# Splitting the off-diagonal inverse products of two tiles over both PSUM partition halves, with a separate evacuation per tile

A Trainium2 kernel in raw Bass, reviewed for correctness before it was run.

## The reference

~~~python
import math
import jax, jax.numpy as jnp
from jax import lax
import numpy as np
D_MODEL = 2048
BATCH = 1
SEQ = 512
DEPTH = 2
N_MIXERS = 4
MIX_WIDTH = D_MODEL
GROUP_WIDTH = MIX_WIDTH // N_MIXERS
HEAD_DIM = 128
N_HEADS = GROUP_WIDTH // HEAD_DIM
GLA_DK = HEAD_DIM // 2
GLA_DV = HEAD_DIM
GLA_RANK = 16
GLA_GATE_NORM = 16.0
GLA_CHUNK = 64
SWA_KV_HEADS = N_HEADS // 2
SWA_WINDOW = 128
DIFF_DQK = HEAD_DIM // 2
DIFF_BLOCK = 128
GDN_CONV = 4
GDN_CHUNK = 64
NORM_EPS = 1e-6
PROJ_SIZES = (
    N_HEADS * GLA_DK, N_HEADS * GLA_DK, N_HEADS * GLA_DV, GLA_RANK, GROUP_WIDTH,
    N_HEADS * HEAD_DIM, SWA_KV_HEADS * HEAD_DIM, SWA_KV_HEADS * HEAD_DIM, GROUP_WIDTH,
    N_HEADS * 2 * DIFF_DQK, N_HEADS * 2 * DIFF_DQK, N_HEADS * HEAD_DIM, GROUP_WIDTH,
    3 * GROUP_WIDTH, N_HEADS, N_HEADS, GROUP_WIDTH,
)
PROJ_WIDTH = 7192
kernel_name = "hybrid_parallel_heads_gla_swa_diff_gdn"
def rms_norm(x, g):
    xf = x.astype(jnp.float32)
    y = xf * lax.rsqrt(jnp.mean(xf * xf, axis=-1, keepdims=True) + NORM_EPS)
    return (y * g.astype(jnp.float32)).astype(x.dtype)
def l2_norm(x):
    return x * lax.rsqrt(jnp.sum(x * x, axis=-1, keepdims=True) + NORM_EPS)
def alibi_slopes():
    n = 2 * N_HEADS
    s = jnp.asarray(2.0 ** (-8.0 * np.arange(1, n + 1) / n), dtype=jnp.float32)
    return s[0::2], s[1::2]
def causal_conv(x, w):
    K, C = w.shape
    return lax.conv_general_dilated(x, w[:, None, :], window_strides=(1,), padding=[(K - 1, 0)],
                                    dimension_numbers=('NWC', 'WIO', 'NWC'), feature_group_count=C)
def gla_mixer(q, k, v, lr, w_lr2, b_lr2, norm_g):
    dt = q.dtype
    Bn, T, _ = q.shape
    C = GLA_CHUNK
    N = T // C
    g = jax.nn.log_sigmoid((lr @ w_lr2 + b_lr2).astype(jnp.float32)) / GLA_GATE_NORM
    def ch(t, d):
        return t.astype(jnp.float32).reshape(Bn, N, C, N_HEADS, d).transpose(0, 3, 1, 2, 4)
    qc = ch(q, GLA_DK) * GLA_DK ** -0.5
    kc = ch(k, GLA_DK)
    vc = ch(v, GLA_DV)
    b = jnp.cumsum(ch(g, GLA_DK), axis=3)
    b_last = b[:, :, :, -1:, :]
    q_dec = qc * jnp.exp(b)
    k_inv = kc * jnp.exp(-b)
    causal = jnp.tril(jnp.ones((C, C), dtype=bool))
    a = jnp.where(causal, jnp.einsum('bhncd,bhnsd->bhncs', q_dec, k_inv), 0.0)
    o_intra = jnp.einsum('bhncs,bhnsv->bhncv', a, vc)
    u = jnp.einsum('bhncd,bhncv->bhndv', kc * jnp.exp(b_last - b), vc)
    decay = jnp.exp(b_last[:, :, :, 0, :])
    def step(S, inp):
        u_n, d_n = inp
        return d_n[..., None] * S + u_n, S
    S0 = jnp.zeros((Bn, N_HEADS, GLA_DK, GLA_DV), jnp.float32)
    _, S_prev = lax.scan(step, S0, (jnp.moveaxis(u, 2, 0), jnp.moveaxis(decay, 2, 0)))
    o_inter = jnp.einsum('bhncd,nbhdv->bhncv', q_dec, S_prev)
    o = rms_norm(o_intra + o_inter, norm_g)
    return o.transpose(0, 2, 3, 1, 4).reshape(Bn, T, N_HEADS * GLA_DV).astype(dt)
def swa_mixer(q, k, v, q_g, k_g, sinks, slopes):
    dt = q.dtype
    Bn, T, _ = q.shape
    W = SWA_WINDOW
    N = T // W
    G = SWA_KV_HEADS
    R = N_HEADS // G
    d = HEAD_DIM
    q = rms_norm(q.astype(jnp.float32).reshape(Bn, N, W, G, R, d), q_g).transpose(0, 3, 4, 1, 2, 5)
    k = rms_norm(k.astype(jnp.float32).reshape(Bn, N, W, G, d), k_g).transpose(0, 3, 1, 2, 4)
    v = v.astype(jnp.float32).reshape(Bn, N, W, G, d).transpose(0, 3, 1, 2, 4)
    def band(t):
        prev = jnp.pad(t, ((0, 0), (0, 0), (1, 0), (0, 0), (0, 0)))[:, :, :-1]
        return jnp.concatenate([prev, t], axis=3)
    kb, vb = band(k), band(v)
    s = jnp.einsum('bgrnid,bgnjd->bgrnij', q, kb) * d ** -0.5
    i = jnp.arange(W)[:, None]
    j = jnp.arange(2 * W)[None, :]
    dist = i + W - j
    key_pos = jnp.arange(N)[:, None, None] * W + j[None] - W
    valid = (dist >= 0) & (dist < W) & (key_pos >= 0)
    m_h = slopes.reshape(G, R, 1, 1, 1)
    s = jnp.where(valid, s - m_h * dist.astype(jnp.float32), -jnp.inf)
    sink = sinks.astype(jnp.float32).reshape(1, G, R, 1, 1, 1)
    mx = jnp.maximum(jnp.max(s, axis=-1, keepdims=True), sink)
    p = jnp.exp(s - mx)
    p = p / (jnp.sum(p, axis=-1, keepdims=True) + jnp.exp(sink - mx))
    o = jnp.einsum('bgrnij,bgnjd->bgrnid', p, vb)
    return o.transpose(0, 3, 4, 1, 2, 5).reshape(Bn, T, N_HEADS * d).astype(dt)
def diff_mixer(q, k, v, q_g, k_g, lam, subln_g, slopes, lambda_init):
    dt = q.dtype
    Bn, T, _ = q.shape
    H = N_HEADS
    dq = DIFF_DQK
    BLK = DIFF_BLOCK
    N = T // BLK
    q = rms_norm(q.astype(jnp.float32).reshape(Bn, T, H, 2, dq), q_g).transpose(0, 2, 3, 1, 4) * dq ** -0.5
    k = rms_norm(k.astype(jnp.float32).reshape(Bn, T, H, 2, dq), k_g).transpose(0, 2, 3, 1, 4)
    v = v.astype(jnp.float32).reshape(Bn, T, H, HEAD_DIM).transpose(0, 2, 1, 3)
    lam = lam.astype(jnp.float32)
    lam_full = jnp.exp(jnp.sum(lam[0] * lam[1])) - jnp.exp(jnp.sum(lam[2] * lam[3])) + lambda_init
    qb = jnp.moveaxis(q.reshape(Bn, H, 2, N, BLK, dq), 3, 0)
    key_pos = jnp.arange(T)
    m_h = slopes.reshape(1, H, 1, 1, 1)
    def block(args):
        q_blk, n = args
        s = jnp.einsum('bhmid,bhmjd->bhmij', q_blk, k)
        dist = (n * BLK + jnp.arange(BLK))[:, None] - key_pos[None, :]
        s = jnp.where(dist >= 0, s - m_h * dist.astype(jnp.float32), -jnp.inf)
        p = jax.nn.softmax(s, axis=-1)
        w = p[:, :, 0] - lam_full * p[:, :, 1]
        return jnp.einsum('bhij,bhjd->bhid', w, v)
    o = lax.map(block, (qb, jnp.arange(N)))
    o = rms_norm(o, subln_g) * (1.0 - lambda_init)
    o = jnp.moveaxis(o, 0, 2).reshape(Bn, H, T, HEAD_DIM).transpose(0, 2, 1, 3)
    return o.reshape(Bn, T, H * HEAD_DIM).astype(dt)
def gdn_mixer(qkv, beta_raw, a_raw, conv_w, A_log, dt_bias, norm_g):
    dt = qkv.dtype
    Bn, T, _ = qkv.shape
    H = N_HEADS
    d = HEAD_DIM
    C = GDN_CHUNK
    N = T // C
    qkv = jax.nn.silu(causal_conv(qkv, conv_w)).astype(jnp.float32)
    q, k, v = jnp.split(qkv, 3, axis=-1)
    def ch(t):
        return t.reshape(Bn, N, C, H, d).transpose(0, 3, 1, 2, 4)
    qc = l2_norm(ch(q)) * d ** -0.5
    kc = l2_norm(ch(k))
    vc = ch(v)
    beta = jax.nn.sigmoid(beta_raw.astype(jnp.float32)).reshape(Bn, N, C, H).transpose(0, 3, 1, 2)
    g = -jnp.exp(A_log.astype(jnp.float32)) * jax.nn.softplus(a_raw.astype(jnp.float32) + dt_bias.astype(jnp.float32))
    g = g.reshape(Bn, N, C, H).transpose(0, 3, 1, 2)
    dec = jnp.cumsum(g, axis=-1)
    tril = jnp.tril(jnp.ones((C, C), dtype=bool))
    strict = jnp.tril(jnp.ones((C, C), dtype=bool), -1)
    diff = dec[..., :, None] - dec[..., None, :]
    dmask = jnp.where(tril, jnp.exp(jnp.where(tril, diff, 0.0)), 0.0)
    kb = kc * beta[..., None]
    M = jnp.where(strict, jnp.einsum('bhncd,bhnsd->bhncs', kb, kc) * dmask, 0.0)
    eye = jnp.eye(C, dtype=jnp.float32)
    Tm = lax.linalg.triangular_solve(M + eye, jnp.broadcast_to(eye, M.shape), left_side=True,
                                     lower=True, unit_diagonal=True)
    u = jnp.einsum('bhncs,bhnsv->bhncv', Tm, vc * beta[..., None])
    w = jnp.einsum('bhncs,bhnsk->bhnck', Tm, kb * jnp.exp(dec)[..., None])
    qk = jnp.einsum('bhncd,bhnsd->bhncs', qc, kc) * dmask
    q_dec = qc * jnp.exp(dec)[..., None]
    k_end = kc * jnp.exp(dec[..., -1:] - dec)[..., None]
    d_last = jnp.exp(dec[..., -1])
    def step(S, inp):
        u_n, w_n, qd_n, qk_n, ke_n, dl_n = inp
        v_new = u_n - jnp.einsum('bhck,bhkv->bhcv', w_n, S)
        o_n = jnp.einsum('bhck,bhkv->bhcv', qd_n, S) + jnp.einsum('bhcs,bhsv->bhcv', qk_n, v_new)
        S = S * dl_n[..., None, None] + jnp.einsum('bhck,bhcv->bhkv', ke_n, v_new)
        return S, o_n
    S0 = jnp.zeros((Bn, H, d, d), jnp.float32)
    xs = (jnp.moveaxis(u, 2, 0), jnp.moveaxis(w, 2, 0), jnp.moveaxis(q_dec, 2, 0),
          jnp.moveaxis(qk, 2, 0), jnp.moveaxis(k_end, 2, 0), jnp.moveaxis(d_last, 2, 0))
    _, o = lax.scan(step, S0, xs)
    o = rms_norm(o, norm_g)
    return o.transpose(1, 0, 3, 2, 4).reshape(Bn, T, H * d).astype(dt)
def hybrid_layer(x, norm_g, w_in, w_out, gla_w_lr2, gla_b_lr2, gla_norm_g, swa_q_norm_g, swa_k_norm_g,
                 swa_sinks, diff_q_norm_g, diff_k_norm_g, diff_lambda, diff_subln_g, gdn_conv_w, gdn_A_log,
                 gdn_dt_bias, gdn_norm_g, lambda_init):
    h = rms_norm(x, norm_g)
    p = jnp.einsum('btd,dp->btp', h, w_in)
    offs = np.cumsum(np.array(PROJ_SIZES))[:-1].tolist()
    (aq, ak, av, alr, az, bq, bk, bv, bz, cq, ck, cv, cz, dqkv, dbeta, da, dz) = jnp.split(p, offs, axis=-1)
    slopes_b, slopes_c = alibi_slopes()
    ya = gla_mixer(aq, ak, av, alr, gla_w_lr2, gla_b_lr2, gla_norm_g) * jax.nn.silu(az)
    yb = swa_mixer(bq, bk, bv, swa_q_norm_g, swa_k_norm_g, swa_sinks, slopes_b) * jax.nn.silu(bz)
    yc = diff_mixer(cq, ck, cv, diff_q_norm_g, diff_k_norm_g, diff_lambda, diff_subln_g, slopes_c,
                    lambda_init) * jax.nn.silu(cz)
    yd = gdn_mixer(dqkv, dbeta, da, gdn_conv_w, gdn_A_log, gdn_dt_bias, gdn_norm_g) * jax.nn.silu(dz)
    y = jnp.concatenate([ya, yb, yc, yd], axis=-1)
    return x + jnp.einsum('btm,md->btd', y, w_out)
def setup_inputs(seed: int = 0) -> dict:
    key = jax.random.key(seed)
    ks = jax.random.split(key, 20)
    f32 = jnp.float32
    nrm = lambda k, shape: jax.random.normal(k, shape, f32)
    dt = jnp.exp(jax.random.uniform(ks[17], (DEPTH, N_HEADS), f32) * (math.log(0.1) - math.log(0.001)) + math.log(0.001))
    return {
        'x': nrm(ks[0], (BATCH, SEQ, D_MODEL)),
        'norm_g': 1.0 + 0.02 * nrm(ks[1], (DEPTH, D_MODEL)),
        'w_in': nrm(ks[2], (DEPTH, D_MODEL, PROJ_WIDTH)) * D_MODEL ** -0.5,
        'w_out': nrm(ks[3], (DEPTH, MIX_WIDTH, D_MODEL)) * MIX_WIDTH ** -0.5,
        'gla_w_lr2': nrm(ks[4], (DEPTH, GLA_RANK, N_HEADS * GLA_DK)) * GLA_RANK ** -0.5,
        'gla_b_lr2': 0.1 * nrm(ks[5], (DEPTH, N_HEADS * GLA_DK)),
        'gla_norm_g': 1.0 + 0.02 * nrm(ks[6], (DEPTH, GLA_DV)),
        'swa_q_norm_g': 1.0 + 0.02 * nrm(ks[7], (DEPTH, HEAD_DIM)),
        'swa_k_norm_g': 1.0 + 0.02 * nrm(ks[8], (DEPTH, HEAD_DIM)),
        'swa_sinks': nrm(ks[9], (DEPTH, N_HEADS)),
        'diff_q_norm_g': 1.0 + 0.02 * nrm(ks[10], (DEPTH, DIFF_DQK)),
        'diff_k_norm_g': 1.0 + 0.02 * nrm(ks[11], (DEPTH, DIFF_DQK)),
        'diff_lambda': 0.1 * nrm(ks[12], (DEPTH, 4, DIFF_DQK)),
        'diff_subln_g': 1.0 + 0.02 * nrm(ks[13], (DEPTH, HEAD_DIM)),
        'gdn_conv_w': nrm(ks[14], (DEPTH, GDN_CONV, 3 * GROUP_WIDTH)) * GDN_CONV ** -0.5,
        'gdn_A_log': jnp.log(jax.random.uniform(ks[15], (DEPTH, N_HEADS), f32, 1.0, 16.0)),
        'gdn_dt_bias': dt + jnp.log(-jnp.expm1(-dt)),
        'gdn_norm_g': 1.0 + 0.02 * nrm(ks[16], (DEPTH, HEAD_DIM)),
    }
def reference(x, norm_g, w_in, w_out, gla_w_lr2, gla_b_lr2, gla_norm_g, swa_q_norm_g, swa_k_norm_g, swa_sinks,
              diff_q_norm_g, diff_k_norm_g, diff_lambda, diff_subln_g, gdn_conv_w, gdn_A_log, gdn_dt_bias,
              gdn_norm_g):
    for l in range(DEPTH):
        lambda_init = 0.8 - 0.6 * math.exp(-0.3 * l)
        x = hybrid_layer(x, norm_g[l], w_in[l], w_out[l], gla_w_lr2[l], gla_b_lr2[l], gla_norm_g[l],
                         swa_q_norm_g[l], swa_k_norm_g[l], swa_sinks[l], diff_q_norm_g[l], diff_k_norm_g[l],
                         diff_lambda[l], diff_subln_g[l], gdn_conv_w[l], gdn_A_log[l], gdn_dt_bias[l],
                         gdn_norm_g[l], lambda_init)
    return x
_drawn_inputs = setup_inputs
def setup_inputs(seed=0):
    import zlib
    import numpy as np
    out = dict(_drawn_inputs(seed))
    spreads = {}
    factors = {'gla_b_lr2': 3.2,
     'gla_norm_g': 6.782,
     'swa_q_norm_g': 8.0,
     'swa_k_norm_g': 8.0,
     'diff_q_norm_g': 8.0,
     'diff_k_norm_g': 8.0,
     'diff_lambda': 4.35,
     'diff_subln_g': 8.0,
     'gdn_norm_g': 7.168,
     'swa_sinks': 64.0}
    for name, (base, spread) in spreads.items():
        noise = np.random.default_rng([zlib.crc32(name.encode()), seed]).standard_normal(out[name].shape)
        drawn = base * np.exp(spread * noise) if base else spread * noise
        out[name] = __import__('jax').numpy.asarray(drawn.astype(out[name].dtype))
    for name, factor in factors.items():
        out[name] = (out[name] * factor).astype(out[name].dtype)
    return out
~~~

## The kernel before

This version passed the check below.

Parts that the change does not touch are left out, as marked.

~~~python
import math
from contextlib import ExitStack
import concourse.bass as bass
import numpy as np
from concourse import mybir
F32 = mybir.dt.float32
F32R = mybir.dt.float32r
U8 = mybir.dt.uint8
ALU = mybir.AluOpType
ACT = mybir.ActivationFunctionType
AX = mybir.AxisListType
P = 128
DEPTH, SEQ, D_MODEL = 2, 512, 2048
TILES = SEQ // P
KT = D_MODEL // P
GW = 512
HEADS, HD, DK = 4, 128, 64
CH = 64
RANK = 16
EPS = 1e-6
BIG = 3.0e38
SLOPES_B = [2.0 ** -(n + 1) for n in range(0, 2 * HEADS, 2)]
SLOPES_C = [2.0 ** -(n + 1) for n in range(1, 2 * HEADS, 2)]
OFF = dict(aq=0, av=512, alr=1024, az=1040, bq=1552, bkv=2064, bz=2576, cq=3088, ck=3600, cv=4112, cz=4624,
           dq=5136, dk=5648, dv=6160, dbeta=6672, da=6676, dz=6680)
CHUNKS = ["dq", "dk", "dv", "dz", "bz", "az", "aq", "av", "bq", "bkv", "cq", "ck", "cv", "cz"]
GATES = ("dz", "az", "bz", "cz")
OUT_GROUPS = [3, 0, 1, 2]
IN_KTS = len(CHUNKS) * KT
OUT_KTS = TILES * 3 * HEADS
LAST_KTS = TILES * HEADS
LAYER_KTS = IN_KTS + OUT_KTS + LAST_KTS
PAIRS = LAYER_KTS // 2
RAW, HI, RING = 3, 3, 4
FIRST_HI = KT // 2
NSM = RANK + 2 * HEADS
SM = 32
SMALL_ROWS = P - 8
SLOT = dict(dq=4, dk=5, dv=8, dz=3, bz=4, az=5, aq=6, av=7, bq=8, bkv=9, cq=3, ck=11, cv=12, cz=5)
Y_TURNED = dict(dz=10, az=13)
FIRST_SLOT, SLOTS = 3, 11
GDN_STAGES = dict(dz=4, bz=10, az=10, aq=9, av=9)
CONV = dict(dq=10, dk=11, dv=12)
XSLOT = 6
X_PIECES = [range(0, 1), range(1, 2), range(2, 4), range(4, 8), range(8, 12), range(12, 16)]
PC = dict(norm=0, y=16, gq_b=32, gk_b=33, gq_c=34, gk_c=35, conv=36)
NPC = 36 + 12 * 4
PR = dict(sink=0, alog=4, dtb=8, lam=12, linit=12 + 4 * DK, one_less=13 + 4 * DK)
NPR = 14 + 4 * DK
LEVELS = 6
BLK = 32
GAP = 9
# ... lines 53 to 65 left out
        return 1
def names(fmt, *ranges):
    out = [""]
    for r in ranges:
        out = [f"{a}{'.' if a else ''}{x}" for a in out for x in r]
    return [fmt + x for x in out] if fmt else out
T = range(TILES)
H = range(HEADS)
SUBST = range(BLK - 2, 0, -1)
TWOS = range(TILES // 2)
def gdn_pe():
    out = []
    for u in TWOS:
        a, b = 2 * u, 2 * u + 1
        out += [f"{a}.nat", f"{b}.nat", f"{a}.kk", f"{b}.kk", f"{a}.kq", f"{b}.kq"]
        out += [f"u{u}.{x}" for x in ("y", "tx", "q", "fin")]
        out += ([f"{a}.ks", f"{a}.qs"] if u else []) + [f"u{u}.pt", f"{a}.tr", f"{a}.s", f"{a}.o", f"{b}.ks", f"{b}.qs"]
        out += [f"{b}.tr"] + ([f"{b}.s"] if b < TILES - 1 else []) + [f"{b}.o"]
    return out
def gdn_act():
    out = []
    for u in TWOS:
        a, b = 2 * u, 2 * u + 1
        out += [f"{t}.{x}" for t in (a, b) for x in "sqq sqk v ex lnk rk irk".split()]
        out += [f"{t}.cut{i}" for t in (a, b) for i in range(P // BLK)] + ([f"{t}.gate" for t in T] if u == 0 else [])
        if u:
            out += [f"{a-1}.lno", f"{a-1}.ro"]
        out += [f"u{u}.{x}" for x in "y y7 tt0 tt2".split()] + [f"{a}.sqo", f"{a}.lno", f"{a}.ro", f"{b}.sqo"]
    return out + [f"{TILES-1}.lno", f"{TILES-1}.ro"]
def gdn_dve():
    y = "y0 y1 y2 y3".split()
    out = [f"{t}.dx{h}" for t in (0, 1) for h in H]
    for u in TWOS:
        a, b = 2 * u, 2 * u + 1
        out += [f"{a}.{x}" for x in "ke red cq nb ei".split()]
        if u:
            out += [f"{a-1}.redo", f"{a-1}.mo"]
        out += ([f"{b}.ke"] if b < TILES - 1 else []) + [f"{b}.red", f"{b}.cq", f"u{u}.xi", f"{b}.nb", f"{b}.ei"]
        out += [f"{t}.nt{h}" for t in (a, b) for h in H] + [f"{a}.qk", f"{b}.qk", f"u{u}.up", f"u{u}.first"]
        out += [f"u{u}.{x}{i}" for i in SUBST for x in ("row", "part", "sum")]
        out += [f"u{u}.in{i}" for i in range(P // BLK)] + [f"{a}.r", f"{b}.r"]
        out += [f"{a-1}.{x}" for x in y] if u else [f"{t}.g3" for t in T]
        out += [f"u{u}.xt", f"u{u}.x"]
        out += [f"u{u}.tt1"] + ([f"{a}.{x}" for x in "rn0 rn1 rn2 rn qs".split()] if u else []) + [f"{a}.w"]
        out += ([f"{a}.s{h}" for h in range(3)] if u else []) + [f"{a}.s", f"{a}.o"]
        out += [f"{a+2}.dx{h}" for h in H] if u + 1 < len(TWOS) else []
        out += [f"{b}.{x}" for x in "rn0 rn1 rn2 rn qs".split()] + [f"{a}.redo", f"{a}.mo", f"{b}.w"]
        out += [f"{a}.{x}" for x in y] + ([f"{b}.s{x}" for x in ("0", "1", "2", "")] if b < TILES - 1 else [])
        out += [f"{b}.o"] + ([f"{b+2}.dx{h}" for h in H] if u + 1 < len(TWOS) else [])
    return out + [f"{TILES-1}.{x}" for x in ["redo", "mo"] + y]
GLA_PE = "u cum a us o".split()
GLA_ACT = "abs e l eb enb gate sqo0 sqo1 lno ro".split()
QUADS = range(P // BLK)
GLA_DVE = ("g gh gl qd ki".split() + [f"qk{r}{c}" for r in QUADS for c in QUADS] +
           [f"d{j}{c}" for j in range(2) for c in QUADS] +
           "at0 at1 u0 s00 s01 u1 s10 s11 g3 redo y0 y1 y2 y3".split())
def swa_pe():
    out = []
    for t in T:
        out += ([f"{t-1}.pv"] if t else []) + [f"{t}.{x}" for x in "tr s0 s1 pt0 pt1".split()]
    return out + [f"{TILES-1}.pv"]
SWA_ACT = "gate qT kT p0 p1 p2 p3 es PT0".split()
SWA_DVE = "b0 b1 b2 b3 mx mxs nm es g3 den rd PT1 y0 y1 y2 y3".split()
TURNED = "q0 q1 k0 k1".split()
NORM_ACT = "bq bk cq ck lnb lnc rb rc".split()
NORM_DVE = "redb redc bq bk cq ck".split()
TWO_HEADS = 2
def dif_pe():
    out = []
    for t in reversed(T):
        if t < TWO_HEADS:
            out += [f"{t}.{x}" for x in "s0 s1 t0 v0 t1 v1".split()]
        else:
            out += [f"{t}.{x}" for x in "s0 s1 t0 v0 s2 t1 v1 s3 t2 v2 t3 v3".split()]
    return out
def dif_act():
    out = []
    for t in reversed(T):
        old = [f"{t+1}.lno", f"{t+1}.ro"] if t < TILES - 1 else []
        if t < TWO_HEADS:
            out += [f"{t}.{x}" for x in "gate p00 p01 p10 p11".split()] + old
            out += [f"{t}.{x}" for x in "p20 p21 p30 p31 wT0 wT1 sqo".split()]
        else:
            out += [f"{t}.{x}" for x in "gate p00 p01".split()] + old + [f"{t}.wT0"]
            out += [f"{t}.{x}" for h in H[1:] for x in (f"p{h}0", f"p{h}1", f"wT{h}")] + [f"{t}.sqo"]
    return out + ["0.lno", "0.ro"]
def dif_dve():
    out = []
    for t in reversed(T):
        redo, y = ([f"{t+1}.redo"], [f"{t+1}.y{h}" for h in H]) if t < TILES - 1 else ([], [])
        if t < TWO_HEADS:
            out += [f"{t}.{x}" for x in "b00 b01 b10 b11 m0".split()] + redo
            out += [f"{t}.{x}" for x in "b20 b21 b30 b31 m1 r0 c0 w0 w1".split()] + y
            out += [f"{t}.{x}" for x in "r1 c1 w2 w3 g3 os".split()]
        else:
            out += [f"{t}.{x}" for x in "b00 b01 m00 m01".split()] + redo
            out += [f"{t}.{x}" for x in "r0 c0 w0 b10 b11 m10 m11".split()] + y
            out += [f"{t}.{x}" for x in "r1 c1 w1".split()]
            out += [f"{t}.{x}" for h in H[2:] for x in (f"b{h}0", f"b{h}1", f"m{h}0", f"m{h}1", f"r{h}", f"c{h}", f"w{h}")]
            out += [f"{t}.g3", f"{t}.os"]
    return out + [f"0.{x}" for x in "redo y0 y1 y2 y3".split()]
def hybrid_trunk(nc, x, wstream, wsmall, pcol, prow, wlr, cf, masks, out, rows, hops):
    ctx = ExitStack()
    with ctx:
        def sb(name, shape, dt=F32):
            return ctx.enter_context(nc.sbuf_tensor(name, shape, dt))
        def sem(name):
            return ctx.enter_context(nc.semaphore(name))
# ... lines 174 to 225 left out
        acc = [ctx.enter_context(nc.psum_tensor(f"acc{i}", [P, GW], F32)) for i in range(4)]
        banks = ctx.enter_context(nc.psum_tensor("mix", [P, 4, GW], F32))
        mix = [banks[:, i] for i in range(4)]
        mh = [m.rearrange("p (h c) -> p h c", h=HEADS) for m in mix]
        U = dict(S=unit(8, 0), W=unit(8, 1), R=(unit(8, 3), unit(7, 3)), QS=(unit(8, 2), gen[1]),
                 KE=(unit(9, 0), unit(9, 1)), QK=(unit(9, 2), unit(9, 3)), NT=(unit(7, 0), unit(7, 1)),
                 EX=(unit(6, 0), unit(6, 1)), EI=(unit(6, 2), unit(6, 3)), TT=(unit(13, 0), unit(13, 1)))
        U["SQ"] = slot(13)[:, 2:4].rearrange("p a (h c) -> p (a h) c", h=HEADS)
        two_tt = slot(13)[:, 0:2].rearrange("p a (h c) -> p (a h) c", h=HEADS)
        X2 = slot(13)[:, 2].rearrange("p (n r c) -> p n r c", n=4, r=2)
        X2_by_r = slot(13)[:, 2].rearrange("p (n r c) -> p r n c", n=4, r=2)
# ... lines 237 to 240 left out
        Y2 = slot(13)[:, 3].rearrange("p (j c) -> p j c", j=2)
        Y7 = slot(7)[CH:P, 2].rearrange("p (n c) -> p n c", n=8)
        y_out = banks[:, 2:4, 0:256]
        p_out = banks[:, 2:4, 256:512]
        end_fin = mix[0].rearrange("p (n c) -> p n c", n=8)
        end_pt = mix[1].rearrange("p (n c) -> p n c", n=8)
        gs = [dict(ss=general[:, 0, 64 * i:64 * i + 8], lnk=general[:, 0, 64 * i + 8:64 * i + 12],
                   rk=general[:, 0, 64 * i + 12:64 * i + 16], irk=general[:, 0, 64 * i + 16:64 * i + 20],
# ... lines 249 to 253 left out
        V = dict(T0=s12[:, 128:384], G=s12[:, 384:640], EB=s12[:, 640:896],
                 ENB=s12[:, 896:1152], EBT=s12[:, 0:128].rearrange("p (j q c) -> p j q c", j=2, q=2),
                 QD=s13[:, 0:256], KI=s13[:, 256:512],
                 GH=halves[:, 0:256], GL=halves[:, 256:512], UPTO=halves[:, 512:640],
                 QKT=s12[:, 1536:2048], GATE=unit(13, 3), SQO=gen[1], AT=gen[0],
                 S=s13[:, 768:1536].rearrange("p (s p2 c) -> p s p2 c", s=3, p2=2))
        s6 = slot(6).rearrange("p a b -> p (a b)")
        s7 = slot(7).rearrange("p a b -> p (a b)")
        W = dict(SQ=s6[:, 0:768].rearrange("p (g c) -> p g c", c=HD), QT=unit(6, 2), GATE=unit(6, 3),
                 SB=s7[:, 0:1024].rearrange("p (h c) -> p h c", h=HEADS),
                 PT=s7[:, 1024:2048].rearrange("p (h c) -> p h c", h=HEADS))
        turned_piece = dict(q0=smT[:, 0:256], q1=smT[:, 256:512], k0=wlr_sb[:, :], k1=s6[:, 768:1024])
        RQ = general[:, :, :].rearrange("p a (g c) -> p (a g) c", c=DK)
        f10 = [slot(10)[:, i] for i in range(4)]
        Z = dict(S=((f10[0], f10[1]), (f10[2], f10[3])), WT=(unit(4, 0), unit(4, 1)), OS=unit(4, 2), SQO=unit(4, 3),
                 GATE=unit(13, 0))
# ... lines 270 to 295 left out
        N_ACC = len(CHUNKS) + 2 * TILES
# ... lines 297 to 309 left out
        X_ACT = Steps(sem("x_act"), [f"{s}{k}" for k in range(KT) for s in ("hi", "sq")])
        X_DVE = Steps(sem("x_dve"), [s for n in range(2) for s in [f"lo{4*n+i}" for i in range(4)] + [f"pair{n}"] +
# ... lines 312 to 314 left out
        S_PE = Steps(sem("setup_pe"), ["rsum", "small", "ba", "dec"] + [f"yT{k}" for k in range(2 * HEADS, KT)])
        Y_DVE = Steps(sem("y_turned"), [f"{c}{r}{f}" for c in Y_TURNED for r in range(P // BLK) for f in range(P // BLK)])
        S_ACT = Steps(sem("setup_act"), ["lnr", "lnx", "rrow", "xr", "half", "ba", "eb", "aab", "ea", "la", "A", "L", "LT", "decs"] +
                      [f"yhi{k}" for k in range(KT)])
        S_DVE = Steps(sem("setup_dve"), ["smT", "b1", "beta", "nbeta", "av", "sp",
                                                                    "glog", "gA", "zero_tt"] +
                      [f"ylo{k}" for k in range(KT)])
        CONV_DVE = Steps(sem("conv_dve"), [x for c in ("dq", "dk", "dv") for b in range(5)
                                           for x in ([f"{c}{b}{s}" for s in ("t2", "t1", "t0")] if b < 4 else []) +
                                           ([f"{c}{b-1}mul"] if b else [])])
        CONV_ACT = Steps(sem("conv_act"), [x for c in ("dq", "dk", "dv")
                                           for x in [f"{c}{b}t3" for b in range(4)] + [f"{c}{b}" for b in range(4)]])
        D_PE = Steps(sem("gdn_pe"), gdn_pe())
        D_ACT = Steps(sem("gdn_act"), gdn_act())
        D_DVE = Steps(sem("gdn_dve"), gdn_dve())
        A_PE = Steps(sem("gla_pe"), names("", T, GLA_PE))
        A_ACT = Steps(sem("gla_act"), names("", T, GLA_ACT))
        A_DVE = Steps(sem("gla_dve"), ["zero_s", "zero_a", "upto"] + names("", T, GLA_DVE))
        B_PE = Steps(sem("swa_pe"), swa_pe())
        B_ACT = Steps(sem("swa_act"), names("", T, SWA_ACT))
        B_DVE = Steps(sem("swa_dve"), names("", T, SWA_DVE))
        T_DVE = Steps(sem("turned_dve"), names("", T, TURNED))
        Q_ACT = Steps(sem("scaled_act"), [f"q{t}" for t in T])
        N_ACT = Steps(sem("norm_act"), names("", T, NORM_ACT))
        N_DVE = Steps(sem("norm_dve"), names("", T, NORM_DVE))
        back = list(reversed(T))
        C_PE = Steps(sem("dif_pe"), dif_pe())
        C_ACT = Steps(sem("dif_act"), dif_act())
        C_DVE = Steps(sem("dif_dve"), dif_dve())
# ... lines 344 to 422 left out
        def _(pe):
# ... lines 424 to 463 left out
            def gdn(l):
                q, k, v = (slot(CONV[c]) for c in ("dq", "dk", "dv"))
                def quarters():
                    for x in range(2):
                        for g in range(2):
                            for j in range(2):
                                for r in range(2):
                                    n = 2 * g + x
                                    yield (x, n, 2 * g + r, slice(CH * j, CH * j + CH), j, slice(CH * r, CH * r + CH), r,
                                           slice(CH * n, CH * n + CH))
                def done(step, last):
                    last.then_inc(D_PE.sem, D_PE.one(step))
                def dve_at(step):
                    pe.wait_ge(D_DVE.sem, D_DVE.at(l, step))
                def act_at(step):
                    pe.wait_ge(D_ACT.sem, D_ACT.at(l, step))
                def natural(t):
# ... lines 481 to 488 left out
                for u in TWOS:
# ... lines 490 to 497 left out
                    yield
                    act_at(f"{a}.v")
                    dve_at(f"{a}.ke")
                    natural(b)
                    yield
                    act_at(f"{b}.v")
                    if b < TILES - 1:
                        dve_at(f"{b}.ke")
# ... lines 506 to 521 left out
                    yield
                    act_at(f"u{u}.y")
                    dve_at(f"u{u}.xt")
                    plain()
                    for x, n, h, js, j, rs_, r, ns in quarters():
                        last = nc.tensor.matmul(p_out[js, r, ns], XT2[rs_, n, js], Y2[rs_, j, ns],
                                                start=True, stop=True)
                    done(f"u{u}.q", last)
                    yield
                    dve_at(f"u{u}.x")
                    plain()
                    for x in range(2):
                        for h in H:
                            n, r = 2 * (h // 2) + x, h % 2
                            for j in range(2):
                                js = slice(CH * j, CH * j + CH)
                                nc.tensor.matmul(end_fin[js, 4 * x + h], X2[js, n, r], ident[js, js],
                                                 start=True, stop=True)
                            last = nc.tensor.matmul(end_pt[CH:P, 4 * x + h], U["NT"][x][0:CH, h, CH:P], X2[0:CH, n, r],
                                                    start=True, stop=True)
                    done(f"u{u}.fin", last)
                    if u:
                        products(a, 2, ka, U["S"], "ks")
                        products(a, 3, qa, U["S"], "qs")
                    yield
                    act_at(f"u{u}.y7")
                    dve_at(f"u{u}.tt1")
                    plain()
                    for x in range(2):
                        for h in H:
                            last = nc.tensor.matmul(end_pt[0:CH, 4 * x + h], Y7[:, 4 * x + h],
                                                    U["TT"][x][CH:P, h, CH:P], start=True, stop=True)
                    done(f"u{u}.pt", last)
                    yield
                    act_at(f"u{u}.tt2")
                    dve_at(f"{a}.rn" if u else f"{a}.r")
                    products(a, 0, U["TT"][0], U["R"][0], "tr")
                    yield
                    dve_at(f"{a}.w")
                    products(a, 1, U["KE"][0], U["W"], "s")
                    products(a, 0, U["QK"][0], U["W"], "o")
                    yield
                    dve_at(f"{a}.s")
                    products(b, 2, kb, U["S"], "ks")
                    products(b, 3, qb, U["S"], "qs")
                    yield
                    dve_at(f"{a}.o")
                    dve_at(f"{b}.rn")
                    products(b, 0, U["TT"][1], U["R"][1], "tr")
                    yield
                    dve_at(f"{b}.w")
                    if b < TILES - 1:
                        products(b, 1, U["KE"][1], U["W"], "s")
                    products(b, 0, U["QK"][1], U["W"], "o")
                    yield
            def gla(l, t):
                yield
                if t:
                    pe.wait_ge(A_DVE.sem, A_DVE.at(l, f"{t-1}.y3"))
                else:
                    pe.wait_ge(D_DVE.sem, D_DVE.at(l, f"{TILES-1}.y3"))
                pe.wait_ge(wlr_in, l * 16 + 16)
                nc.tensor.matmul(mix[1][:, 0:256], smT[:, t * P:t * P + P], wlr_sb[:, :],
                                 start=True, stop=True).then_inc(A_PE.sem, A_PE.one(f"{t}.u"))
                yield
                pe.wait_ge(A_DVE.sem, A_DVE.at(l, f"{t}.gl"))
                for part in ("GH", "GL"):
                    last = nc.tensor.matmul(mix[0][:, 0:256], V["UPTO"], V[part],
                                            start=(part == "GH"), stop=(part == "GL"))
                last.then_inc(A_PE.sem, A_PE.one(f"{t}.cum"))
                yield
                yield
                pe.wait_ge(A_DVE.sem, A_DVE.at(l, f"{t}.qk33"))
                plain()
                for p in range(2):
                    for j in range(2):
                        for i in range(2):
                            r, c = slice(CH * j, CH * j + CH), slice(P * p + CH * j, P * p + CH * j + CH)
                            b, h = slice(DK * i, DK * i + DK), 2 * p + i
                            last = nc.tensor.matmul(mh[3 - i][r, h, r], V["QKT"][b, 256 + c.start:256 + c.stop],
                                                    V["QKT"][b, c], start=True, stop=True)
                last.then_inc(A_PE.sem, A_PE.one(f"{t}.a"))
                for h in H:
                    for j in range(2):
                        r = slice(CH * j, CH * j + CH)
                        o = slice(DK * (h % 2), DK * (h % 2) + DK)
                        last = nc.tensor.matmul(mh[j][o, h // 2], V["KI"][r, DK * h:DK * h + DK],
# ... lines 609 to 615 left out
                for h in H:
                    b, p = slice(DK * (h % 2), DK * (h % 2) + DK), h // 2
                    o = mh[3 if h % 2 else 1]
                    for j in range(2):
                        r = slice(CH * j, CH * j + CH)
                        last = nc.tensor.matmul(o[r, h], V["QKT"][b, P * p + CH * j:P * p + CH * j + CH],
                                                V["S"][b, (2 * t + j) % 3, p], start=False, stop=h > 1)
                last.then_inc(A_PE.sem, A_PE.one(f"{t}.o"))
# ... lines 624 to 850 left out
        def _(act):
            act.sem_inc(acc_free, 4)
            act.sem_inc(xout, 1)
            def take_out(l, c, banks=range(4)):
                q = CHUNKS.index(c)
                for b in banks:
                    wait_acc(act, l, q, b, q * KT + KT - 1)
                    r = (xr_half if c in GATES else xr)[:, l, b:b + 1]
                    nc.scalar.activation(slot(SLOT[c])[:, b], acc[b][:, :], ACT.Copy, scale=r) \
                        .then_inc(acc_free, 1)
            def rms(l, St, t, ln, r, src, dst, scale, ready):
# ... lines 862 to 865 left out
            def x_high(l, k):
# ... lines 867 to 871 left out
                elif k in [p.start for p in X_PIECES]:
                    act.wait_ge(xin[[p.start for p in X_PIECES].index(k)], 16)
                nc.scalar.activation(actT_hi[:, k], xT[:, k], ACT.Copy, scale=pcv(l, PC["norm"] + k)) \
                    .then_inc(X_ACT.sem, X_ACT.one(f"hi{k}"))
            def x_square(l, k):
# ... lines 877 to 882 left out
            def x_scale(l):
# ... lines 884 to 893 left out
                act.wait_ge(S_ACT.sem, S_ACT.at(l, "xr"))
                nc.scalar.activation(xr_half[:, l], xr[:, l], ACT.Copy, scale=0.5).then_inc(*s("half"))
                act.wait_ge(S_ACT.sem, S_ACT.at(l, "half"))
            act.dma_start(pcol_all[:, :, :], pcol.rearrange("l p n -> p l n")).then_inc(norm_in, 16)
            act.wait_ge(zeros_done, 1)
            nc.scalar.activation(stat[:, 95:96], zeros[:, :], ACT.Copy)
            act.wait_ge(norm_in, 16)
            def w_hi_first(g):
# ... lines 902 to 904 left out
                for k in range(2):
                    nc.scalar.activation(w_hi[:, g % HI, k], w_raw[:, g % RAW, k], ACT.Copy).then_inc(hi_made, 1)
            for k in range(KT):
                if k == 0:
# ... lines 909 to 922 left out
            for l in range(DEPTH):
                act.dma_start(wlr_sb[:, :], wlr[l:l + 1].rearrange("a r n -> (a r) n")).then_inc(wlr_in, 16)
                x_scale(l)
                def conv_gate(c):
# ... lines 927 to 929 left out
                    for b in range(4):
                        act.wait_ge(acc_free, acc_free_after(l, q, b))
                        nc.scalar.activation(slot(CONV[c])[:, b], slot(SLOT[c])[:, b], ACT.Copy,
                                             scale=pcv(l, PC["conv"] + 4 * (4 * q + b) + 3)) \
                            .then_inc(CONV_ACT.sem, CONV_ACT.one(f"{c}{b}t3"))
# ... lines 935 to 945 left out
                nc.scalar.activation(small[:, :, :], mix[1][:, 0:TILES * 2 * HEADS]
                                     .rearrange("p (t c) -> p t c", t=TILES), ACT.Copy) \
                    .then_inc(S_ACT.sem, S_ACT.one("ba"))
                act.wait_ge(S_ACT.sem, S_ACT.at(l, "ba"))
# ... lines 950 to 962 left out
                act.wait_ge(S_PE.sem, S_PE.at(l, "dec"))
                nc.scalar.activation(glog[:, :, :].rearrange("p t h -> p (t h)"), mix[3][:, 0:16], ACT.Copy) \
                    .then_inc(S_ACT.sem, S_ACT.one("L"))
                turned_logs = slot(SLOT["bz"])[0:TILES * HEADS, 0, 0:P]
                nc.scalar.activation(turned_logs, mix[2][0:TILES * HEADS, 0:P], ACT.Copy) \
                    .then_inc(S_ACT.sem, S_ACT.one("LT"))
                nc.scalar.activation(decs[:, :, :, :].rearrange("p a t h -> p (a t h)"), mix[3][:, 0:48], ACT.Exp) \
# ... lines 970 to 976 left out
                def out_scale(t):
                    mo = gs[t % 2]["mo"]
                    act.wait_ge(D_DVE.sem, D_DVE.at(l, f"{t}.mo"))
                    nc.scalar.activation(mo, mo, ACT.Ln).then_inc(D_ACT.sem, D_ACT.one(f"{t}.lno"))
                    act.wait_ge(D_ACT.sem, D_ACT.at(l, f"{t}.lno"))
                    nc.scalar.activation(mo, mo, ACT.Exp, scale=-0.5).then_inc(D_ACT.sem, D_ACT.one(f"{t}.ro"))
                def gdn():
                    w = lambda st, step: act.wait_ge(st.sem, st.at(l, step))
                    s = lambda step: (D_ACT.sem, D_ACT.one(step))
                    def natural(t):
                        G = gs[t % 2]
                        w(D_PE, f"{t}.nat")
                        nc.scalar.activation(U["SQ"][:, 0:4], mh[0], ACT.Square).then_inc(*s(f"{t}.sqq"))
                        nc.scalar.activation(U["SQ"][:, 4:8], mh[1], ACT.Square).then_inc(*s(f"{t}.sqk"))
                        nc.scalar.activation(U["R"][t % 2], mh[2], ACT.Copy).then_inc(*s(f"{t}.v"))
                        w(D_DVE, f"{t}.dx3")
                        nc.scalar.activation(U["EX"][t % 2], U["EX"][t % 2], ACT.Exp).then_inc(*s(f"{t}.ex"))
# ... lines 994 to 999 left out
                    for u in TWOS:
# ... lines 1001 to 1005 left out
                        for t in (a, b):
                            x = t % 2
                            w(D_DVE, f"{t}.nt3")
                            for i in range(P // BLK):
                                r = slice(BLK * i, BLK * i + BLK)
                                nc.scalar.activation(
                                    N_blk[r].rearrange("p (g x r) c -> p g x r c", g=2, x=2)[:, :, x],
                                    U["NT"][x][r, :, r].rearrange("p (g r) c -> p g r c", g=2), ACT.Copy) \
                                    .then_inc(*s(f"{t}.cut{i}"))
                        if u:
                            out_scale(a - 1)
                        yield
                        for i in range(GAP):
                            yield
                            if u == 0 and i < TILES:
                                if i == 0:
                                    act.wait_ge(acc_free, acc_free_after(l, CHUNKS.index("dz"), 3))
                                nc.scalar.activation(slot(SLOT["bz"])[:, i], slot(SLOT["dz"])[:, i], ACT.Tanh) \
                                    .then_inc(*s(f"{i}.gate"))
                        w(D_PE, f"u{u}.y")
                        nc.scalar.activation(Y2, y_out, ACT.Copy).then_inc(*s(f"u{u}.y"))
                        yield
                        yield
                        w(D_PE, f"u{u}.fin")
                        nc.scalar.activation(Y7, end_pt[CH:P], ACT.Copy).then_inc(*s(f"u{u}.y7"))
                        nc.scalar.activation(two_tt[0:CH, :, 0:CH], end_fin[0:CH], ACT.Copy).then_inc(*s(f"u{u}.tt0"))
                        yield
                        w(D_PE, f"u{u}.pt")
                        nc.scalar.activation(two_tt[0:CH, :, CH:P], end_pt[0:CH], ACT.Copy).then_inc(*s(f"u{u}.tt2"))
                        yield
                        yield
                        w(D_DVE, f"{a}.o")
                        nc.scalar.activation(U["W"], U["QS"][0], ACT.Square).then_inc(*s(f"{a}.sqo"))
                        yield
                        yield
                        out_scale(a)
                        yield
                        w(D_DVE, f"{b}.o")
                        nc.scalar.activation(U["W"], U["QS"][1], ACT.Square).then_inc(*s(f"{b}.sqo"))
                        yield
                delta = gdn()
                for c, n in GDN_STAGES.items():
                    for _ in range(n - 1):
                        next(delta)
                    if c == "bz":
                        act.wait_ge(D_DVE.sem, D_DVE.at(l, f"{TILES-1}.g3"))
                    if c == "aq":
                        act.wait_ge(D_DVE.sem, D_DVE.at(l, f"{TILES-1}.qk"))
                    if c == "az":
                        take_out(l, c)
                        next(delta)
                    else:
                        take_out(l, c, (0, 1))
                        next(delta)
                        take_out(l, c, (2, 3))
                out_scale(TILES - 1)
                for t in T:
# ... lines 1063 to 1076 left out
                    for i in range(2):
                        nc.scalar.activation(V["SQO"][:, i::2], mh[1 + 2 * i][:, i::2], ACT.Square) \
                            .then_inc(*s(f"sqo{i}"))
                    w(A_DVE, "redo")
                    nc.scalar.activation(sa, ss[:, 0:4], ACT.Ln, bias=eps_t[:, :], scale=1.0 / HD) \
                        .then_inc(*s("lno"))
                    w(A_ACT, "lno")
                    nc.scalar.activation(sa, sa, ACT.Exp, scale=-0.5).then_inc(*s("ro"))
                    if CHUNKS[8 + t] == "cq":
                        act.wait_ge(Y_DVE.sem, Y_DVE.at(l, f"dz{P//BLK-1}{P//BLK-1}"))
                    take_out(l, CHUNKS[8 + t])
                def y_hi(k):
# ... lines 1089 to 1094 left out
                    else:
                        act.wait_ge(S_PE.sem, S_PE.at(l, f"yT{k}"))
                        src = mix[k % 4][:, :]
                    nc.scalar.activation(actT_hi[:, k], src, ACT.Copy, scale=pcv(l, PC["y"] + k)) \
                        .then_inc(S_ACT.sem, S_ACT.one(f"yhi{k}"))
                def squares(t):
# ... lines 1101 to 1130 left out
                for t in T:
# ... lines 1132 to 1138 left out
                    w(B_PE, "tr")
                    nc.scalar.activation(W["QT"], mh[0], ACT.Copy, scale=pcv(l, PC["gq_b"])) \
                        .then_inc(*s("qT"))
                    nc.scalar.activation(kv[:, 0:256], mix[1][:, 0:256], ACT.Copy,
                                         scale=pcv(l, PC["gk_b"])).then_inc(*s("kT"))
                    if t + 1 < TILES:
# ... lines 1145 to 1159 left out
                    nc.scalar.activation(W["PT"][:, 0:2, 0:n],
                                         mix[0][:, :].rearrange("p (h c) -> p h c", h=2)[:, :, 0:n], ACT.Copy) \
                        .then_inc(*s("PT0"))
                    if t + 1 < TILES:
# ... lines 1164 to 1175 left out
                for t in T:
                    nc.scalar.activation(slot(SLOT["cq"])[:, t], slot(SLOT["cq"])[:, t], ACT.Copy,
                                         scale=pcv(l, PC["gq_c"])).then_inc(Q_ACT.sem, Q_ACT.one(f"q{t}"))
                for k in range(2 * HEADS, 3 * HEADS):
                    y_hi(k)
                act.wait_ge(S_DVE.sem, S_DVE.at(l, f"ylo{2*HEADS-1}"))
                def dif_scale(t):
                    act.wait_ge(C_DVE.sem, C_DVE.at(l, f"{t}.redo"))
                    nc.scalar.activation(stat[:, 44:48], ss[:, 0:4], ACT.Ln, bias=eps_t[:, :], scale=1.0 / HD) \
                        .then_inc(C_ACT.sem, C_ACT.one(f"{t}.lno"))
                    act.wait_ge(C_ACT.sem, C_ACT.at(l, f"{t}.lno"))
                    nc.scalar.activation(stat[:, 44:48], stat[:, 44:48], ACT.Exp, scale=-0.5) \
                        .then_inc(C_ACT.sem, C_ACT.one(f"{t}.ro"))
                for t in back:
                    w = lambda st, s, t=t: act.wait_ge(st.sem, st.at(l, f"{t}.{s}"))
# ... lines 1191 to 1208 left out
                    if t < TWO_HEADS:
# ... lines 1210 to 1212 left out
                        for g in range(2):
                            w(C_PE, f"t{g}")
                            nc.scalar.activation(Z["WT"][g][:, 0:2 * n], mh[2][:, 0:2 * n], ACT.Copy) \
                                .then_inc(*s(f"wT{g}"))
                    for h in H if t >= TWO_HEADS else ():
# ... lines 1218 to 1220 left out
                        w(C_PE, f"t{h}")
                        nc.scalar.activation(Z["WT"][h % 2][:, 0:n], mh[2][:, 0:n], ACT.Copy).then_inc(*s(f"wT{h}"))
                    w(C_DVE, "os")
                    nc.scalar.activation(Z["SQO"], Z["OS"], ACT.Square).then_inc(*s("sqo"))
                dif_scale(0)
                for k in range(12, 16):
# ... lines 1227 to 1241 left out
        def _(dve):
# ... lines 1243 to 1313 left out
            for l in range(DEPTH):
# ... lines 1315 to 1394 left out
                conv("dv")
                dve.memset(two_tt, 0.0).then_inc(*si("zero_tt"))
                dve.wait_ge(rows_in, 16 * (l + 1))
                for t in range(2):
# ... lines 1399 to 1401 left out
                def gdn_mean(t):
                    G = gs[t % 2]
                    gw(D_ACT, f"{t}.sqo")
                    dve.reduce_sum(G["redo"], U["W"], AX.X).then_inc(*gi(f"{t}.redo"))
                    gw(D_DVE, f"{t}.redo")
                    dve.scalar_tensor_tensor(G["mo"], G["redo"], 1.0 / HD, G["cq"], ALU.mult, ALU.add) \
                        .then_inc(*gi(f"{t}.mo"))
                def gdn_out(t):
                    gz = slot(SLOT["dz"])[:, t].rearrange("p (h c) -> p h c", h=HEADS)
                    gw(D_ACT, f"{t}.ro")
                    gw(D_DVE, f"{t}.g3")
                    for h in H:
# ... lines 1414 to 1440 left out
                def values_of(t):
                    R = U["R"][t % 2]
                    dve.scalar_tensor_tensor(R, R, 1.0 if t else -1.0, cols(gs[t % 2]["irk"]),
                                             ALU.mult, ALU.mult).then_inc(*gi(f"{t}.r"))
                def old_state(t):
                    R = U["R"][t % 2]
# ... lines 1447 to 1471 left out
                def block_inverse(u):
# ... lines 1473 to 1493 left out
                    for i in range(P // BLK):
                        r, c = slice(BLK * i, BLK * i + BLK), BLK * i % CH
                        dve.transpose(X2_cols[r, :, c:c + BLK], Y_blk[r]).then_inc(*gi(f"u{u}.in{i}"))
                for u in TWOS:
# ... lines 1498 to 1524 left out
                    gw(D_PE, f"u{u}.fin")
                    dve.tensor_copy(two_tt[CH:P, :, CH:P], end_fin[CH:P]).then_inc(*gi(f"u{u}.tt1"))
                    if u:
                        old_state(a)
# ... lines 1529 to 1703 left out
                def dif_sum(t):
                    dve.wait_ge(C_ACT.sem, C_ACT.at(l, f"{t}.sqo"))
                    dve.reduce_sum(ss[:, 0:4], Z["SQO"], AX.X).then_inc(C_DVE.sem, C_DVE.one(f"{t}.redo"))
                def dif_out(t):
                    gz = slot(SLOT["cz"])[:, t].rearrange("p (h c) -> p h c", h=HEADS)
                    dve.wait_ge(C_ACT.sem, C_ACT.at(l, f"{t}.ro"))
                    dve.wait_ge(C_DVE.sem, C_DVE.at(l, f"{t}.os"))
                    for h in H:
                        dve.scalar_tensor_tensor(gz[:, h], Z["OS"][:, h], stat[:, 44 + h:45 + h], gz[:, h],
                                                 ALU.mult, ALU.mult).then_inc(C_DVE.sem, C_DVE.one(f"{t}.y{h}"))
                for t in back:
# ... lines 1715 to 1749 left out
                    for h in H if t >= TWO_HEADS else ():
                        S = Z["S"][h % 2]
# ... lines 1752 to 1813 left out
def kernel(**inputs):
# ... lines 1815 to 1817 left out
    L = DEPTH
# ... lines 1819 to 1858 left out
    args = [nc.dram_tensor(k, v.shape, mybir.dt.from_np(v.dtype), kind="ExternalInput").ap()
            for k, v in arrays.items()]
    args.append(nc.dram_tensor("out_x", (D_MODEL, SEQ), F32, kind="ExternalOutput").ap())
    args.append(nc.dram_tensor("rows", (DEPTH, TILES * HEADS, P), F32, kind="Internal").ap())
    args.append(nc.dram_tensor("hops", (DEPTH, 2, P, TILES, GW), F32, kind="Internal").ap())
# ... lines 1864 to 1867 left out
~~~

## The change

The eight small matmuls that form the off-diagonal block of the two tiles' triangular inverses all wrote partitions 0 to 63. The new version sends the first tile's results to the lower half of the bank and the second tile's to the upper half. It alternates the two, so that neighbouring matmuls use different column tiles of the array. ScalarE evacuates each half with its own copy, `tt2` and `tt3`, so the first tile's `tr` product can start after half of the copy work and the second tile waits for `tt3` only when it needs it.

~~~diff
--- before.py
+++ after.py
@@ -89,9 +89,9 @@
         out += [f"{t}.{x}" for t in (a, b) for x in "sqq sqk v ex lnk rk irk".split()]
         out += [f"{t}.cut{i}" for t in (a, b) for i in range(P // BLK)] + ([f"{t}.gate" for t in T] if u == 0 else [])
         if u:
             out += [f"{a-1}.lno", f"{a-1}.ro"]
-        out += [f"u{u}.{x}" for x in "y y7 tt0 tt2".split()] + [f"{a}.sqo", f"{a}.lno", f"{a}.ro", f"{b}.sqo"]
+        out += [f"u{u}.{x}" for x in "y y7 tt0 tt2 tt3".split()] + [f"{a}.sqo", f"{a}.lno", f"{a}.ro", f"{b}.sqo"]
     return out + [f"{TILES-1}.lno", f"{TILES-1}.ro"]
 def gdn_dve():
     y = "y0 y1 y2 y3".split()
     out = [f"{t}.dx{h}" for t in (0, 1) for h in H]
@@ -546,11 +546,11 @@
                     yield
                     act_at(f"u{u}.y7")
                     dve_at(f"u{u}.tt1")
                     plain()
-                    for x in range(2):
-                        for h in H:
-                            last = nc.tensor.matmul(end_pt[0:CH, 4 * x + h], Y7[:, 4 * x + h],
+                    for h in H:
+                        for x in range(2):
+                            last = nc.tensor.matmul(end_pt[CH * x:CH * x + CH, 4 * x + h], Y7[:, 4 * x + h],
                                                     U["TT"][x][CH:P, h, CH:P], start=True, stop=True)
                     done(f"u{u}.pt", last)
                     yield
                     act_at(f"u{u}.tt2")
@@ -566,8 +566,9 @@
                     products(b, 3, qb, U["S"], "qs")
                     yield
                     dve_at(f"{a}.o")
                     dve_at(f"{b}.rn")
+                    act_at(f"u{u}.tt3")
                     products(b, 0, U["TT"][1], U["R"][1], "tr")
                     yield
                     dve_at(f"{b}.w")
                     if b < TILES - 1:
@@ -1030,9 +1031,11 @@
                         nc.scalar.activation(Y7, end_pt[CH:P], ACT.Copy).then_inc(*s(f"u{u}.y7"))
                         nc.scalar.activation(two_tt[0:CH, :, 0:CH], end_fin[0:CH], ACT.Copy).then_inc(*s(f"u{u}.tt0"))
                         yield
                         w(D_PE, f"u{u}.pt")
-                        nc.scalar.activation(two_tt[0:CH, :, CH:P], end_pt[0:CH], ACT.Copy).then_inc(*s(f"u{u}.tt2"))
+                        for x in range(2):
+                            nc.scalar.activation(U["TT"][x][0:CH, :, CH:P], end_pt[CH * x:CH * x + CH, 4 * x:4 * x + 4],
+                                                 ACT.Copy).then_inc(*s(f"u{u}.tt{2+x}"))
                         yield
                         yield
                         w(D_DVE, f"{a}.o")
                         nc.scalar.activation(U["W"], U["QS"][0], ACT.Square).then_inc(*s(f"{a}.sqo"))
~~~

## The check

The check is the build for the chip, then a run in the instruction-level simulator with its race detector on. The run must end, and the outputs must be finite and agree with the reference within bounds. The ways it can end:

A. it passes
B. a data race: two accesses to the same memory (SBUF, PSUM or DRAM) that nothing orders, a PSUM bank conflict among them
C. a semaphore race: a wait that different increments can meet, or an increment or clear that is not ordered with a wait and can change what the wait sees
D. deadlock or hang: instructions wait on each other for ever, whether the build finds the cycle, the simulator stops, or the run times out
E. NaN or inf turns up in an output or on the way
F. wrong values: finite, but they differ from the reference by more than the check allows
G. a read of memory that was never written or still holds another tile's data, or an access out of bounds
H. the build refuses the kernel: no space, an operand or instruction that the hardware rules do not allow, or a check of the builder such as low-precision accumulation
I. the chip stops the program with an error

## The review, before the run

**Step lists.** `gdn_act()` now has `y y7 tt0 tt2 tt3` before `{a}.sqo`. The emission order in `gdn()` on ScalarE is the same, and `f"u{u}.tt{2+x}"` gives tt2 then tt3, one increment each. Counts agree in both trips of `u` and both layers, and no wait is circular. C and D look closed.

**Shapes.** `end_pt[CH*x:CH*x+CH, 4*x:4*x+4]` is 64×4×64, and so is `U["TT"][x][0:CH, :, CH:P]`. Each matmul takes K from partitions 64–127 on both sides. Its output starts at partition 0 or 64, and `end_fin[js, ...]` already uses the (64, 64) position. tt3 reads partitions 64–127 and writes 0–63, both legal quadrant starts. Every matmul has `start=True, stop=True`, so no open accumulation is disturbed.

**Overwriting `end_pt[CH:P]`.** The second tile's result lands where `fin` left the data for `Y7`. The PE waits `act_at(f"u{u}.y7")` first, so that read is finished. Safe.

**TT readers.** `{a}.tr` reads `TT[0]` and waits for tt2. `{b}.tr` reads `TT[1]` and now waits for tt3. tt0 precedes both in ScalarE's order, and `tt1` was awaited before `pt`. Safe.

**Reuse of bank 1 (least trust).** `end_pt` is `mix[1]`. tt3 reads `mix[1]`, partitions 64–127, columns 256–511. The next PE write to that bank is `products(a, 1, U["KE"][0], U["W"], "s")`, guarded in the visible code by `dve_at(f"{a}.w")` alone.

The chain behind that wait is: `{a}.w` follows the PE's `{a}.tr`, and `{a}.tr` follows `act_at(f"u{u}.tt2")`. Formerly tt2 was the whole evacuation, so this chain also freed bank 1. Now tt2 is only the first of two copies. ScalarE may still be running tt3 when tt2's count arrives, and nothing in the chain reaches tt3. The new `act_at(f"u{u}.tt3")` stands before `{b}.tr`, after `{a}.s` has been issued.

Other routes that could supply the edge:
- A later D_ACT count cannot serve. The next step after tt3 is `{a}.sqo`, which waits on DVE `{a}.o`, later than `{a}.s`.
- `acc_free` could serve only if a `take_out` fell between tt3 and `s`. ScalarE's yields appear to give 21 stages per `u`, since `GDN_STAGES` sums to 42. On that count `pt`, `tr` and `s` are stages 16, 17 and 18 for `u=0`, all inside `az` (15–24). For `u=1` they are 37, 38 and 39, inside `av` (34–42). No chunk boundary lies between, and `take_out(az)` comes after stage 23.
- ScalarE's program order says only that tt3 follows tt2, not that it precedes a PE instruction.

So a PE write and a ScalarE read of the same bytes of bank 1 are unordered in both trips. In time the gap is probably comfortable: four products and a DVE multiply pass before `s`. Values would then likely be right, but a detector that goes by semaphore ordering reports the pair. The Trainium skill's PSUM page also asks for PSUM to be guarded per bank and quadrant. The repair is to wait for tt3 before `{a}.s`.

**Bank 0.** `{a}.tr` writes `mix[0]` while tt3 may read `mix[1]`. The banks differ. `end_fin`'s readers, tt0 and tt1, are done by then. Safe.

**Numerics and uninitialised reads.** The products are the same, only moved to other partitions. Each copied region is fully written by four matmuls per tile.

Chances: A 9%, B 84%, C 1%, D 1%, E 0.5%, F 2%, G 0.5%, H 2%, I 0%.

Forecast: B.

## The result

The version failed with a data race.

~~~text
PsumBankConflict: PSUM bank conflict (core 0): PE WRITE(mix) and the earlier Activation READ(mix) both use PSUM bank 5, partitions 64-95, and nothing orders them: the earlier instruction is Activation instruction #137 and engine PE is only synchronized with Activation instructions through #136. Two engines may not access one 2048-byte PSUM bank within the same 32-partition quadrant at the same time, reads included and whether or not their bytes overlap (here partitions 64-127 on Activation and 0-127 on PE): the bank is one single-ported RAM per partition and the hardware does not arbitrate. On trn2 the NEFF runs to completion and NRT reports TRAINIUM_NC_ERROR_TYPE_PSUM_COLLISION (NRT_EXEC_COMPLETED_WITH_ERR, code 1004), a colliding read can return corrupted data and a colliding Activation or DVE write is mostly dropped; measured for every pairing of a PE write, an Activation read or write and a DVE read or write in one block, clean across quadrants and across banks. Order the two with a semaphore wait, or put them on different banks. (neuron-cc's scheduler fences such pairs, in a pass concourse does not run; Tile serializes the accesses to each PSUM bank.)
Prior Instruction I-12588 : ACT Activation out=[dt.float32@slots_set+21056:[[22528, 64], [128, 4], [1, 64]]] in=[dt.float32@mix_set+131840:[[2048, 64], [1, 256]], 0, 1, 0] func=ActivationFunctionType.Copy  update:S[gdn_act]++1
Current Instruction I-4265 :  PE Matmult wait:S[gdn_dve]>=135 out=[dt.float32@mix_set+512:[[2048, 128], [1, 128]]] in=[dt.float32@slots_set+10752:[[22528, 128], [1, 128]], dt.float32@slots_set+12288:[[22528, 128], [1, 128]]] start_tensor_calc=True stop_tensor_calc=True tile_size=(128, 128) tile_position=(0, 0) 
~~~

## The repair

A later version passed the same check. Against the failing version:

~~~diff
--- before.py
+++ after.py
@@ -552,28 +552,28 @@
                             last = nc.tensor.matmul(end_pt[CH * x:CH * x + CH, 4 * x + h], Y7[:, 4 * x + h],
                                                     U["TT"][x][CH:P, h, CH:P], start=True, stop=True)
                     done(f"u{u}.pt", last)
                     yield
                     act_at(f"u{u}.tt2")
                     dve_at(f"{a}.rn" if u else f"{a}.r")
                     products(a, 0, U["TT"][0], U["R"][0], "tr")
                     yield
                     dve_at(f"{a}.w")
+                    act_at(f"u{u}.tt3")
                     products(a, 1, U["KE"][0], U["W"], "s")
                     products(a, 0, U["QK"][0], U["W"], "o")
                     yield
                     dve_at(f"{a}.s")
                     products(b, 2, kb, U["S"], "ks")
                     products(b, 3, qb, U["S"], "qs")
                     yield
                     dve_at(f"{a}.o")
                     dve_at(f"{b}.rn")
-                    act_at(f"u{u}.tt3")
                     products(b, 0, U["TT"][1], U["R"][1], "tr")
                     yield
                     dve_at(f"{b}.w")
                     if b < TILES - 1:
                         products(b, 1, U["KE"][1], U["W"], "s")
                     products(b, 0, U["QK"][1], U["W"], "o")
                     yield
             def gla(l, t):
                 yield
~~~

## Which parts matter

Each of these was run through the same check:

- only the part of the repair at lines 561 to 561 (from `products(a, 1, U["KE"][0], U["W"], "s")`) of the failing version: passed the check
- only the part of the repair at lines 570 to 570 (from `act_at(f"u{u}.tt3")`) of the failing version: failed with a data race, as before

## Why

**The lines.** The change split one evacuation of `end_pt` into two ScalarE copies, `f"u{u}.tt{2+x}"`, and moved the second tile's result to partitions 64–127. The PE's wait `act_at(f"u{u}.tt2")` kept its name but now covers only the first copy. The wait for the other, `act_at(f"u{u}.tt3")`, was put before `products(b, 0, U["TT"][1], U["R"][1], "tr")`, the product that reads the copied data. The PE overwrites the bank sooner, at `products(a, 1, U["KE"][0], U["W"], "s")`, where the visible wait is only `dve_at(f"{a}.w")`.

**Matching the message.** `mix` has 2048 elements per partition, 512 per bank. The read at `mix_set+131840` is 64·2048 + 768, so it covers partitions 64–127 of `mix[1]`, columns 256–511. Its output at `slots_set+21056` is slot 13 (20480) plus unit 1 (512) plus column 64, which is `U["TT"][1][0:CH, :, CH:P]`. That is tt3.

The write at `mix_set+512` covers all 128 partitions of `mix[1]`, columns 0–127. Its operands at 12288 and 10752 are `unit(9, 0)` and `unit(8, 1)`, that is `U["KE"][0]` and `U["W"]`. That is the first matmul of `{a}.s`.

The trip can be counted from `gdn_dve()`: 8 dx steps, 19 through `1.ei`, 27 after the nt steps, 31 through `u0.first`, and 121 after 30 substitution rounds of three. Then come four `in` (125), two `r` (127), four `g3` (131), `xt` and `x` (133), `tt1` (134) and `0.w` (135). The failing wait `S[gdn_dve]>=135` is `0.w`, so this is `u=0` of the first layer.

**Order of events.**
1. ScalarE issues tt2 and then tt3.
2. The PE passes `act_at(f"u{u}.tt2")` and issues `{a}.tr`.
3. VectorE produces `{a}.w`.
4. The PE passes `dve_at(f"{a}.w")` and writes `mix[1]`.

Nothing in steps 2 to 4 depends on tt3. The tool says the same: PE is synchronised with Activation through #136, and tt3 is #137. In the version before, the single copy made tt2 the whole evacuation, so the same chain freed the bank.

The reported pair touches disjoint columns and counts because bank and quadrant are shared. Later matmuls of the same product would reach columns 256–511 if `products` walks the heads in 128-column steps; its body is among the lines left out.

**The repair.** It adds `act_at(f"u{u}.tt3")` before `{a}.s`, and that line alone passed. It is a real cure: tt3's count, raised by the copy itself, must now arrive before the PE writes the bank. The `tr` product still starts after tt2, so the split keeps its purpose.

Removing the later `act_at(f"u{u}.tt3")` cures nothing; alone it failed as before. With the earlier wait in place it is redundant, because the PE passes that wait first in its own program order.

**Not settled.** The message reports one conflict, in `u=0` of the first layer; `u=1` and the second layer do not appear in it, though the lines are the same there. Whether `{b}.tr` would race on `U["TT"][1]` with no tt3 wait at all was not shown.

## On a chip

Yes, if the two overlap in time. The Trainium skill's PSUM page reports that a TensorE write and a ScalarE read in one bank and quadrant, even at disjoint columns, raise a collision error (status 1004), and that colliding reads mostly return wrong data, here part of `U["TT"][1]`. Whether they overlap depends on how long `{a}.tr` and `{a}.w` take against tt3, and nothing shown measures that.

## The review in hindsight

The review forecast B and named the exact pair: tt3's read of `mix[1]` against `products(a, 1, U["KE"][0], U["W"], "s")`. The deciding step was to ask what the old tt2 wait also protected: "Formerly tt2 was the whole evacuation, so this chain also freed bank 1." It then looked for another edge through `{a}.sqo` and `acc_free` and found none, which the tool's "only synchronized with Activation instructions through #136" agrees with. The repair it proposed is the line that passed alone.

One point the report does not confirm: it called the pair accesses to "the same bytes of bank 1". The reported matmul writes columns 0–127 while tt3 reads 256–511. The conflict is by bank and quadrant, and shared bytes would come at most with later matmuls of the same product.

## What to carry to other kernels

When one evacuation copy is split into several, list every wait on the old step's name. Each such wait may have protected both the copied data and the reuse of the PSUM bank. For every piece, check that its completion is ordered before the first later access to that bank and quadrant by another engine, reads included, as well as before the first use of the data; the access to the bank can come earlier. Check by bank and 32-partition quadrant, since disjoint columns do not separate two engines.
